# A change to a kernel

A Trainium2 kernel in raw Bass. Each change is traced through the code before it is run; then its result is given, and at the end why.

## The inputs

From the reference program:

~~~python
D_MODEL = 1024
BATCH = 1
SEQ = 256
DEPTH = 1
CHUNK = 64
N_MEM = 256
HEAD_DIM = 64
D_MIX = D_MODEL
FOX_HEADS = D_MIX // 2 // HEAD_DIM
CHK_HEADS = D_MIX // 2 // HEAD_DIM
D_FOX = FOX_HEADS * HEAD_DIM
D_CHK = CHK_HEADS * HEAD_DIM
LEFT_CHUNKS = 8
BAND = (LEFT_CHUNKS + 1) * CHUNK
MAX_REL = 128
N_REL = 2 * MAX_REL + 1
Q_BLOCK = 128
MEM_HEADS = 4
MEM_HEAD_DIM = D_MODEL // MEM_HEADS
D_FF = 4 * D_MODEL
EPS = 1e-6
D_IN = 3 * D_FOX + FOX_HEADS + 3 * D_CHK
GDN_HEAD_K = 128
GDN_HEAD_V = 128
GDN_HEADS = D_MODEL // GDN_HEAD_V
GDN_CONV = 4
GDN_CHUNK = 64
GDN_QK_DIM = GDN_HEADS * GDN_HEAD_K
GDN_V_DIM = GDN_HEADS * GDN_HEAD_V
GDN_CONV_DIM = 2 * GDN_QK_DIM + GDN_V_DIM
ATT_HEAD_DIM = 128
ATT_HEADS = D_MODEL // ATT_HEAD_DIM
ATT_KV_HEADS = 2
ATT_Q_DIM = ATT_HEADS * ATT_HEAD_DIM
ATT_KV_DIM = ATT_KV_HEADS * ATT_HEAD_DIM
IDX_HEADS = 8
IDX_DIM = 64
TOPK_MAX = 256
ROPE_THETA = 500000.0
ROPE_FRACTION = 4
D_FF_2 = 4 * D_MODEL
_drawn_inputs = setup_inputs
def setup_inputs(seed=0):
    out = dict(first_inputs(seed))
    for name, value in second_inputs(seed + 1).items():
        if name != "x":
            out[name + "_2"] = value
    return out
def setup_inputs(seed=0):
    import zlib
    import numpy as np
    out = dict(_drawn_inputs(seed))
    spreads = {}
    factors = {'norm_mix_g_2': 6.238,
     'gdn_norm_g_2': 8.0,
     'q_norm_g_2': 23.12,
     'k_norm_g_2': 22.991,
     'norm_mlp_g_2': 15.334}
    for name, (base, spread) in spreads.items():
        noise = np.random.default_rng([zlib.crc32(name.encode()), seed]).standard_normal(out[name].shape)
        drawn = base * np.exp(spread * noise) if base else spread * noise
        out[name] = __import__('jax').numpy.asarray(drawn.astype(out[name].dtype))
    for name, factor in factors.items():
        out[name] = (out[name] * factor).astype(out[name].dtype)
    return out
~~~

## The kernel

This version passes the check below. Parts that the changes do not touch are left out, as marked.

~~~python
from contextlib import ExitStack
import numpy as np
import concourse.bass as bass
from concourse import mybir
F32 = mybir.dt.float32
F32R = mybir.dt.float32r
ALU = mybir.AluOpType
ACT = mybir.ActivationFunctionType
AX_X = mybir.AxisListType.X
P = 128
S = 256
NT = S // P
# ... lines 13 to 18 stand in the diff
CHUNK, MAX_REL = 64, 128
MH, MD = 4, 256
FF = 4096
GH, GD = 8, 128
AH, AKV, AD = 8, 2, 128
IH, ID = 8, 64
# ... lines 25 to 32 stand in the diff
LEVELS = 7
# ... lines 34 to 51 left out
    for cc, cs, half in ((C_COS, C_SIN, AR), (C_ICOS, C_ISIN, IR)):
# ... lines 53 to 61 left out
V_GAIN, V_NARROW = 0, 8 * KC
# ... lines 63 to 78 left out
def weight_units(w):
    units, of = [], {}
    def rows(name, c0, n, k0, kc):
        return w[name][0, k0 * P:(k0 + kc) * P, c0:c0 + n].rearrange("(c p) n -> p c n", p=P)
    def group(tag, form, name, c0, ncol, kchunks=KC):
        ids = []
        if form == "B":
            for c in range(c0, c0 + ncol, 256):
                ids.append(len(units))
                units.append(dict(form="B", src=rows(name, c, 256, 0, KC), banks=[None]))
        else:
            for c in range(c0, c0 + ncol, 512):
                for k in range(0, kchunks, 4):
# ... lines 92 to 98 stand in the diff
    group("cq", "B", "w_in", O_CQ, 512)
    group("ck", "B", "w_in", O_CK, 512)
    group("cv", "A", "w_in", O_CV, 512)
# ... lines 102 to 110 stand in the diff
    group("aq", "A", "w_in_2", O_AQ, 1024)
    group("qkv", "B", "w_in_2", O_QKV, 3 * D)
    group("z", "A", "w_in_2", O_Z, D)
# ... lines 114 to 125 stand in the diff
            if u["form"] == "A" and bank % 2:
                raise ValueError("pairs of banks are aligned")
# ... lines 128 to 138 left out
    def wait(self, eng, sem, k=1):
        key = (id(eng), id(sem))
        self.seen[key] = self.seen.get(key, 0) + k
        eng.wait_ge(sem, self.seen[key])
def build_program(nc, w, consts, small, rel, out):
    units, of = weight_units(w)
    NU = len(units)
    ctx = ExitStack()
    with ctx:
        def sb(name, shape, dt=F32, at=ctx):
# ... lines 149 to 157 stand in the diff
        xn = sb("xn", [P, NT, D])
        cst = sb("cst", [P, N_CONST])
        sm = sb("sm", [P, N_SMALL])
        gcol = sm[:, V_GAIN:V_NARROW].rearrange("p (j c) -> p j c", c=KC)
# ... lines 162 to 167 left out
        stat = sb("stat", [P, 64])
        rstd = sb("rstd", [P, 64])
# ... lines 170 to 172 left out
        half = sb("half", [P, 32])
        junk = sb("junk", [P, 512])
# ... lines 175 to 188 left out
        mqT = sb("mqT", [P, KC, S], at=r1)
# ... lines 190 to 196 left out
        mem = y
# ... lines 198 to 203 left out
        hid_hi = sb("hid_hi", [P, FF // P, S], F32R, at=r2)
        hid_lo = sb("hid_lo", [P, FF // P, S], F32R, at=r2)
        hid_r = sb("hid_r", [P, 2, 512], at=r2)
        hid_v = sb("hid_v", [P, 2, 512], at=r2)
# ... lines 208 to 260 left out
        acc = [ctx.enter_context(nc.psum_tensor(f"acc{i}", [P, 512], F32)) for i in range(4)]
        aux = [ctx.enter_context(nc.psum_tensor(f"aux{i}", [P, 512], F32)) for i in range(4)]
        w_loaded = [sem(f"w_loaded{i}") for i in range(RAW_SLOTS)]
        w_hi_done, w_lo_done, unit_done = sem("w_hi_done"), sem("w_lo_done"), sem("unit_done")
        tile_done = sem("tile_done")
        acc_free = [sem(f"acc_free{i}") for i in range(4)]
        x_in, id_in, gain_in, mem_in, cst_in, small_in, rel_in, gpost_in = [sem(n) for n in (
            "x_in", "id_in", "gain_in", "mem_in", "cst_in", "small_in", "rel_in", "gpost_in")]
        ss_done, rstd_done, diag_done, nt_tr, nt_hi, nt_lo = [sem(n) for n in (
            "ss_done", "rstd_done", "diag_done", "nt_tr", "nt_hi", "nt_lo")]
        ws_hi_done, ws_lo_done, ws_mm, narrow_copied, narrow_done = [sem(n) for n in (
            "ws_hi_done", "ws_lo_done", "ws_mm", "narrow_copied", "narrow_done")]
        set_done, rel_done = sem("set_done"), sem("rel_done")
# ... lines 274 to 281 stand in the diff
            "set2_done", "ik_done", "rope_i", "iqT_mm", "iqT_copied")]
        idx_mm, idx_relu, idx_acc, aqk_ss, aqk_rms, aqk_scaled, aqk_done, aT_mm, aT_copied = [sem(n) for n in (
            "idx_mm", "idx_relu", "idx_acc", "aqk_ss", "aqk_rms", "aqk_scaled", "aqk_done", "aT_mm", "aT_copied")]
        conv_done, conv2_done, tanh_done, qkv_done = [sem(n) for n in ("conv_done", "conv2_done", "tanh_done", "qkv_done")]
        gate_tanh, tok_mm, tok_copied, tok_sq, tok_ss, tok_rms, tok_done = [sem(n) for n in (
# ... lines 287 to 289 left out
        bt_done, u_done, t_done, y_mm, y_copied, ty_mm, yu_mm = [sem("inv_" + n) for n in (
            "bt", "u", "t", "y_mm", "y_copied", "ty_mm", "yu_mm")]
        r_mm, r_copied, qs_mm, qs_done, o_mm, o_done, o_ss, o_rms, merged_done = [sem("out_" + n) for n in (
            "r_mm", "r_copied", "qs_mm", "qs_done", "o_mm", "o_done", "o_ss", "o_rms", "merged")]
# ... lines 294 to 300 stand in the diff
                act.wait_ge(w_loaded[u % RAW_SLOTS], 16 * (u // RAW_SLOTS + 1))
                if u >= SPLIT_SLOTS:
                    act.wait_ge(unit_done, u - SPLIT_SLOTS + 1)
            cs = slice(0, 2048) if q is None else slice(q * 512, (q + 1) * 512)
            act.activation(w_hi[u % SPLIT_SLOTS][:, cs], w_raw[u % RAW_SLOTS][:, cs], ACT.Copy).then_inc(
                w_hi_done, 4 if q is None else 1)
# ... lines 307 to 313 stand in the diff
            for k in range(KC):
                pe.matmul(o, ws_hi[:, k, cs], h_hi[:, k, :], start=k == 0, stop=False)
# ... lines 316 to 321 left out
        def narrow_tr(pe, n):
            N.wait(pe, narrow_copied)
            for t in range(NT):
                i = pe.transpose(aux[1][:, t * n:(t + 1) * n], narrow[0:n, t * P:(t + 1) * P], cst[0:n, C_ID:C_ID + n])
            i.then_inc(narrow_done, 1)
# ... lines 327 to 333 stand in the diff
                    pe.wait_ge(w_lo_done, 4 * u + (part + 1 if q["form"] == "A" else 2 * part + 2))
            if q["before"] is not None and parts[0] == 0:
# ... lines 336 to 356 stand in the diff
                    cs = slice(kk * 512, (kk + 1) * 512)
                    chunk_ready(k)
                    for t in range(NT):
                        ts = slice(t * P, (t + 1) * P)
# ... lines 361 to 364 left out
            else:
                for part in parts:
# ... lines 367 to 369 left out
                    for k in range(4 * (part % 2), 4 * (part % 2) + 4):
                        cs = slice(k * 256 + m * P, k * 256 + (m + 1) * P)
                        if m == 0:
                            chunk_ready(k)
                        pe.matmul(o, wh[:, cs], hi[:, k, :], start=k == 0, stop=False)
                        pe.matmul(o, wh[:, cs], lo[:, k, :], start=False, stop=False)
# ... lines 376 to 381 stand in the diff
                v -= 1
            return [(b, n + 1) for b, n in zip(q["banks"], units[v]["before"])]
# ... lines 384 to 387 left out
        def nt_act_stats(act, n, src, ready=None):
            for t in range(NT):
                for g in range(2):
                    if ready is not None:
                        ready(g, t)
# ... lines 393 to 420 stand in the diff
        def nt_pe(pe, n, src, banks=range(4)):
            for t in range(NT):
                if GAIN[n] is not None:
                    N.wait(pe, diag_done)
                for j in banks:
                    for kk in range(2):
                        k = 2 * j + kk
                        o, piece = aux[j][:, kk * S + t * P:kk * S + (t + 1) * P], src[:, t, k * P:(k + 1) * P]
# ... lines 429 to 435 left out
        def nt_act(act, n, hi):
            for j in range(4):
                N.wait(act, nt_tr)
                for kk in range(2):
                    k = 2 * j + kk
                    g = 1.0 if GAIN[n] is None else gcol[:, GAIN[n], k:k + 1]
                    act.activation(hi[:, k, :], aux[j][:, kk * S:(kk + 1) * S], ACT.Copy, scale=g).then_inc(nt_hi, 1)
        def nt_dve(dve, n, hi, lo):
            for j in range(4):
                for kk in range(2):
                    k = 2 * j + kk
                    if kk == 0:
                        N.wait(dve, nt_hi, 2)
# ... lines 449 to 454 stand in the diff
        def evac_a(act, u, dsts, scale=1.0):
            act.wait_ge(unit_done, u + 1)
# ... lines 457 to 544 left out
        def dsa_items():
            items = []
            for h in range(AH):
                kv = h // (AH // AKV)
                for t in range(NT):
                    ts, nk = slice(t * P, (t + 1) * P), (t + 1) * P
                    items.append(dict(nk=nk, scale=float(AD) ** -0.5, dv=AD, qk=[(aqT[:, h, ts], akT[:, kv, 0:nk])],
                                      bias=selb[:, t, 0:nk],
                                      v=[av[:, b, kv * AD:(kv + 1) * AD] for b in range(t + 1)],
# ... lines 554 to 610 stand in the diff
        def advance_lo(dve, u, q=None):
            if u + AHEAD < NU:
                unit_lo(dve, u + AHEAD, q)
        EVAC_B = {"fq": (fqT, 0.125), "fk": (fkT, 1.0), "cq": (cqT, 0.125), "ck": (ckT, 1.0), "mk": (mkT, 1.0), "mq": (mqT, 0.0625)}
# ... lines 615 to 618 left out
        def act_group(act, tag):
            for j in range(len(of[tag])):
                advance_hi(act, of[tag][j])
                if j:
                    evacuate(act, tag, j - 1)
            evacuate(act, tag, len(of[tag]) - 1)
        def evacuate(act, tag, j):
            u = of[tag][j]
            if tag in EVAC_B:
                dst, scale = EVAC_B[tag]
                evac_b(act, u, dst[:, 2 * j:2 * j + 2, :], scale)
            elif tag in EVAC_A and units[u]["last"]:
                evac_a(act, u, [EVAC_A[tag][:, t, :] for t in range(NT)])
            elif tag == "mv" and units[u]["last"]:
                g = j // 2
                evac_a(act, u, [mv[:, t, g * 512:(g + 1) * 512] for t in range(NT)])
            elif tag == "iq" and units[u]["last"]:
                evac_a(act, u, [iqk[:, t, 0:IH, :].rearrange("p h d -> p (h d)") for t in range(NT)])
            elif tag == "aq" and units[u]["last"]:
                g = j // 2
                evac_a(act, u, [aqk[:, t, 4 * g:4 * g + 4, :].rearrange("p h d -> p (h d)") for t in range(NT)])
            elif tag == "akv" and units[u]["last"]:
                act.wait_ge(unit_done, u + 1)
                for t in range(NT):
                    b = units[u]["banks"][t]
                    act.activation(aqk[:, t, AH:, :].rearrange("p h d -> p (h d)"), acc[b][:, 0:AKV * AD], ACT.Copy)
                    act.activation(av[:, t, :], acc[b][:, AKV * AD:], ACT.Copy).then_inc(acc_free[b], 1)
# ... lines 646 to 661 left out
        def attention_dve(dve, items, i0, between):
            for i in range(len(items) + 2):
                if i < len(items):
                    at_dve_mask(dve, i0 + i, items[i])
# ... lines 666 to 671 stand in the diff
        g16 = [gate8[:, j, :].rearrange("p (t h) -> p t h", t=NT) for j in range(8)]
        BETA, EG, A_EXP = g16[7], g16[5], gate8[:, 3, 0:8]
        def gates2_act(act):
            N.wait(act, g2_in)
# ... lines 676 to 1177 left out
        def merge_dve(dve, n, g):
# ... lines 1179 to 1184 left out
            dve.drain()
# ... lines 1186 to 1193 stand in the diff
        def wait_added(eng, tag, g, t):
            b, n = released(of[tag][(g + 1) * len(of[tag]) // 2 - 1])[t]
            eng.wait_ge(acc_free[b], n)
# ... lines 1197 to 1203 left out
        def _(sp):
# ... lines 1205 to 1210 left out
            for u in range(NU):
# ... lines 1212 to 1216 left out
                if u == 5:
                    sp.dma_start(relb[:], rel).then_inc(rel_in, 16)
                if u in gpos:
                    name, n = gpos[u]
                    if n:
# ... lines 1222 to 1228 stand in the diff
                for t in range(NT):
                    wait_added(sp, "down", g, t)
                    cs = slice(g * 512, (g + 1) * 512)
                    sp.dma_start(out[t * P:(t + 1) * P, cs], x[:, t, cs]).then_inc(stored, 16)
# ... lines 1233 to 1249 stand in the diff
            aqk_pool(pool)
# ... lines 1251 to 1253 left out
            inv_pool(pool, 0, lambda l: None)
# ... lines 1255 to 1261 stand in the diff
                if g == 0:
# ... lines 1263 to 1300 left out
            act.wait_ge(y_done, len(FOX))
# ... lines 1302 to 1338 stand in the diff
            act_unit(act, "iq", 0)
# ... lines 1340 to 1406 left out
            res_act(act, 1)
# ... lines 1408 to 1424 stand in the diff
        def _(dve):
            dve.memset(half[:], -0.5).then_inc(set_done, 1)
# ... lines 1427 to 1464 left out
            def between(i):
# ... lines 1466 to 1468 left out
                if i == len(FOX) // 2 + 3:
                    nt_dve_diag(dve, "y", 0)
# ... lines 1471 to 1514 stand in the diff
            gates2_dve_in(dve)
# ... lines 1516 to 1585 left out
# ... lines 1586 to 1625 stand in the diff
            mm("fq", fresh=True)
# ... lines 1627 to 1639 left out
            pe.wait_ge(gate_ct, 1)
# ... lines 1641 to 1647 stand in the diff
                if i // 4 < len(MEMU):
# ... lines 1649 to 1653 left out
# ... lines 1654 to 1673 stand in the diff
            mm("iq", 1)
# ... lines 1675 to 1718 left out
# ... lines 1719 to 1729 stand in the diff
# ... lines 1730 to 1744 left out
~~~

## The check

Each version is built for the chip and then run in the instruction-level simulator with its race detector on. The run must end, and the outputs must be finite and agree with the reference within bounds. A version can fail by a data race, a semaphore race, a deadlock, NaN or inf, wrong values, a read of memory that it has not written, or a refusal by the build. The simulator fills memory that was never written with NaN and refuses most reads of bytes that still belong to an earlier tile.

## Change 1, to the kernel above

~~~diff
--- before.py
+++ after.py
@@ -13,6 +13,7 @@
 D = 1024
 KC = D // P
 EPS = 1e-6
+ROOT_D = 1.0 / 32
 NEG = -1e30
 FH, FD = 8, 64
 DFOX = FH * FD
@@ -25,8 +26,8 @@
 TOPK = 64
 ROPE_THETA = 500000.0
 AR, IR = AD // 8, ID // 8
-RAW_SLOTS = 3
-SPLIT_SLOTS = 2
+RAW_SLOTS = 4
+SPLIT_SLOTS = 3
 AHEAD = SPLIT_SLOTS - 1
 C_ID, C_CAUSAL, C_ZERO, C_SEL, C_DMASK = 0, 128, 384, 640, 648
 C_LEVEL = C_DMASK + P
@@ -92,7 +93,7 @@
                     ids.append(len(units))
                     units.append(dict(form="A", src=rows(name, c, 512, k, 4), k0=k, first=k == 0,
                                       last=k == kchunks - 4, banks=[None, None]))
-        of[tag] = ids
+        of[tag] = of.get(tag, []) + ids
     group("fq", "B", "w_in", O_FQ, 512)
     group("fk", "B", "w_in", O_FK, 512)
     group("fv", "A", "w_in", O_FV, 512)
@@ -102,9 +103,11 @@
     group("mk", "B", "w_mk", 0, D)
     group("mv", "A", "w_mv", 0, D)
     group("out", "A", "w_out", 0, D)
-    group("mq", "B", "w_mq", 0, D)
+    group("mq", "A", "w_mq", 0, 512)
+    group("mq", "B", "w_mq", 512, 512)
     group("mo", "A", "w_mo", 0, D)
-    group("ff1", "B", "w_ff1", 0, FF)
+    group("ff1", "A", "w_ff1", 0, 512)
+    group("ff1", "B", "w_ff1", 512, FF - 512)
     group("ff2", "A", "w_ff2", 0, D, FF // P)
     group("akv", "A", "w_in_2", O_AKV, 512)
     group("iq", "A", "w_in_2", O_IQ, 512)
@@ -114,12 +117,9 @@
     group("ga", "A", "w_in_2", O_GA, D)
     group("gb", "A", "w_in_2", O_GB, D)
     group("out2", "A", "w_out_2", 0, D)
-    group("up", "B", "w_mlp_up_2", 0, FF)
+    group("up", "A", "w_mlp_up_2", 0, 512)
+    group("up", "B", "w_mlp_up_2", 512, FF - 512)
     group("down", "A", "w_mlp_down_2", 0, D, FF // P)
-    for u in units:
-        u["tiles"] = False
-    for tag in ("out", "mo", "ff2", "out2", "down"):
-        units[of[tag][-1]]["tiles"] = True
     bank, uses = 0, [0] * 4
     for u in units:
         if u["form"] == "B" or u["first"]:
@@ -149,9 +149,11 @@
             return at.enter_context(nc.sbuf_tensor("s_" + name, shape, dt))
         def sem(name):
             return ctx.enter_context(nc.semaphore(name))
-        w_raw = [sb(f"w_raw{i}", [P, 2048]) for i in range(RAW_SLOTS)]
+        r0 = ExitStack()
+        w_raw = [sb(f"w_raw{i}", [P, 2048], at=r0) for i in range(RAW_SLOTS)]
+        r0.close()
+        w_lo = [sb(f"w_lo{i}", [P, 2048], F32R) for i in range(RAW_SLOTS)]
         w_hi = [sb(f"w_hi{i}", [P, 2048], F32R) for i in range(SPLIT_SLOTS)]
-        w_lo = [sb(f"w_lo{i}", [P, 2048], F32R) for i in range(SPLIT_SLOTS)]
         h_hi = sb("h_hi", [P, KC, S], F32R)
         h_lo = sb("h_lo", [P, KC, S], F32R)
         x = sb("x", [P, NT, D])
@@ -274,8 +276,9 @@
         gate_v, gate_a, gate_tr, gate_ct, sel_done = [sem(n) for n in ("gate_v", "gate_a", "gate_tr", "gate_ct", "sel_done")]
         sc_done, l_done, p_done, pt_done, ptc_done, pv_done, rinv_done, y_done = [sem(n) for n in (
             "sc_done", "l_done", "p_done", "pt_done", "ptc_done", "pv_done", "rinv_done", "y_done")]
-        x_done, relu_done, hid_hi_done, hid_lo_done = [sem(n) for n in (
-            "x_done", "relu_done", "hid_hi_done", "hid_lo_done")]
+        x_done, relu_done, hid_tr, hid_hi_done, hid_lo_done = [sem(n) for n in (
+            "x_done", "relu_done", "hid_tr", "hid_hi_done", "hid_lo_done")]
+        mq_tr, mq_copied = sem("mq_tr"), sem("mq_copied")
         stored = sem("stored")
         g2_in, g2_a, g2_g, g2_tr, g2_ct, g2_sel, g2_tm, g2_eg = [sem("g2_" + n) for n in ("in", "a", "g", "tr", "ct", "sel", "tm", "eg")]
         set2_done, ik_done, rope_i, iqT_mm, iqT_copied = [sem(n) for n in (
@@ -294,7 +297,6 @@
         def ident():
             return cst[:, C_ID:C_ID + P]
         N = Count()
-        SS_AFTER = {"p_out": 16, "p_mo": 24, "p_ff2": 32}
         GAIN = {"mem": 0, "mix": 1, "y": 2, "mpre": 3, "memo": None, "ff": 4, "mix2": 5, "merged": None, "mlp2": 6}
         def unit_hi(act, u, q=None):
             if not q:
@@ -307,7 +309,7 @@
         def unit_lo(dve, u, q=None):
             dve.wait_ge(w_hi_done, 4 * u + (4 if q is None else q + 1))
             cs = slice(0, 2048) if q is None else slice(q * 512, (q + 1) * 512)
-            dve.tensor_tensor(w_lo[u % SPLIT_SLOTS][:, cs], w_raw[u % RAW_SLOTS][:, cs], w_hi[u % SPLIT_SLOTS][:, cs].bitcast(F32),
+            dve.tensor_tensor(w_lo[u % RAW_SLOTS][:, cs], w_raw[u % RAW_SLOTS][:, cs], w_hi[u % SPLIT_SLOTS][:, cs].bitcast(F32),
                               ALU.subtract).then_inc(w_lo_done, 4 if q is None else 1)
         def narrow_mm(pe, c0, n):
             o, cs = aux[0][0:n, 0:S], slice(c0, c0 + n)
@@ -327,7 +329,7 @@
         def unit_mm(pe, u, hi, lo, fresh=None, parts=range(4)):
             def chunk_ready(k):
                 if fresh is not None:
-                    pe.wait_ge(nt_lo, KC * fresh + k + 1)
+                    pe.wait_ge(nt_lo, fresh + k + 1)
             q = units[u]
             def split_ready(part):
                 if q["form"] == "A" or part < 2:
@@ -336,21 +338,8 @@
                 for b, n in zip(q["banks"], q["before"]):
                     if n:
                         pe.wait_ge(acc_free[b], n)
-            wh, wl = w_hi[u % SPLIT_SLOTS], w_lo[u % SPLIT_SLOTS]
-            if q["tiles"]:
-                for t in range(NT):
-                    o, ts = acc[q["banks"][t]][:], slice(t * P, (t + 1) * P)
-                    for kk in range(4):
-                        k, cs = q["k0"] + kk, slice(kk * 512, (kk + 1) * 512)
-                        if t == 0:
-                            split_ready(kk)
-                            chunk_ready(k)
-                        pe.matmul(o, hi[:, k, ts], wh[:, cs], start=False, stop=False)
-                        pe.matmul(o, hi[:, k, ts], wl[:, cs], start=False, stop=False)
-                        i = pe.matmul(o, lo[:, k, ts], wh[:, cs], start=False, stop=kk == 3)
-                    if t == 0:
-                        i.then_inc(tile_done, 1)
-            elif q["form"] == "A":
+            wh, wl = w_hi[u % SPLIT_SLOTS], w_lo[u % RAW_SLOTS]
+            if q["form"] == "A":
                 for kk in parts:
                     split_ready(kk)
                     k = q["k0"] + kk
@@ -376,6 +365,32 @@
                         i = pe.matmul(o, wl[:, cs], hi[:, k, :], start=False, stop=k == KC - 1)
             if parts[-1] == 3:
                 i.then_inc(unit_done, 1)
+        def pair_mm(pe, u, hi, lo, fresh=None, before_t=None):
+            q = units[u]
+            if q["before"] is not None:
+                for b, n in zip(q["banks"], q["before"]):
+                    if n:
+                        pe.wait_ge(acc_free[b], n)
+            for t in range(NT):
+                if before_t is not None:
+                    before_t(t)
+                o, ts = acc[q["banks"][t]][:], slice(t * P, (t + 1) * P)
+                for v in (u, u + 1):
+                    r = units[v]
+                    wh, wl = w_hi[v % SPLIT_SLOTS], w_lo[v % RAW_SLOTS]
+                    for kk in range(4):
+                        k, cs = r["k0"] + kk, slice(kk * 512, (kk + 1) * 512)
+                        if t == 0:
+                            pe.wait_ge(w_lo_done, 4 * v + kk + 1)
+                        if fresh is not None:
+                            pe.wait_ge(nt_lo, fresh + KC * t + k + 1)
+                        pe.matmul(o, hi[:, k, ts], wh[:, cs], start=r["first"] and kk == 0, stop=False)
+                        pe.matmul(o, hi[:, k, ts], wl[:, cs], start=False, stop=False)
+                        i = pe.matmul(o, lo[:, k, ts], wh[:, cs], start=False, stop=r["last"] and kk == 3)
+                    if t == NT - 1:
+                        i.then_inc(unit_done, 1)
+                if t == 0:
+                    i.then_inc(tile_done, 1)
         def released(u):
             q, v = units[u], u
             while units[v]["before"] is None:
@@ -393,28 +408,32 @@
                     square(act, n, g, t, src[:, t, g * 512:(g + 1) * 512])
         def square(act, n, g, t, piece):
             c = 4 * NCOL[n] + 2 * g + t
-            act.activation(junk[:], piece, ACT.Square, accum_out=stat[:, c:c + 1]).then_inc(ss_done, 1)
+            s = 1.0 if n == "y" else ROOT_D
+            act.activation(junk[:], piece, ACT.Square, scale=s, accum_out=stat[:, c:c + 1]).then_inc(ss_done, 1)
             N.wait(act, ss_done)
         NCOL = {"mem": 0, "mix": 1, "y": 2, "mpre": 3, "ff": 4, "mix2": 5, "mlp2": 6, "p_out": 7, "p_mo": 8, "p_ff2": 9}
-        def rstd_pool(pool, n, behind=False):
-            pool.wait_ge(set_done, 1)
-            for t in range(NT):
-                c = 4 * NCOL[n] + t
-                N.wait(pool, ss_done, (3, 1)[t] if behind else 2)
-                pool.tensor_tensor(stat[:, c:c + 1], stat[:, c:c + 1], stat[:, c + 2:c + 3], ALU.add)
-                pool.drain()
-                pool.tensor_scalar(stat[:, c:c + 1], stat[:, c:c + 1], 1.0 / D, EPS, ALU.mult, ALU.add)
-                pool.drain()
-                pool.tensor_tensor(rstd[:, c:c + 1], stat[:, c:c + 1], half[:, 0:1], ALU.pow).then_inc(rstd_done, 1)
+        SQUARES = [(n, g, t) for n in ("mix", "mem") for t in range(NT) for g in range(2)]
+        SQUARES += [("y", g, t) for g in range(2) for t in range(NT)]
+        for post, pre in (("p_out", "mpre"), ("p_mo", "ff"), ("p_ff2", "mix2")):
+            SQUARES += [(post, 0, 0), (post, 0, 1), (post, 1, 0), (pre, 0, 0), (pre, 1, 0), (post, 1, 1), (pre, 0, 1), (pre, 1, 1)]
+        SQUARES += [("mlp2", g, t) for g in range(2) for t in range(NT)]
+        def squares_until(n, g, t):
+            return SQUARES.index((n, g, t)) + 1
+        def rstd_pool(pool, n, t):
+            c = 4 * NCOL[n] + t
+            pool.wait_ge(ss_done, squares_until(n, 1, t))
+            pool.tensor_scalar(stat[:, c:c + 1], stat[:, c:c + 1], stat[:, c + 2:c + 3], EPS, ALU.add, ALU.add)
+            pool.drain()
+            pool.tensor_tensor(rstd[:, c:c + 1], stat[:, c:c + 1], half[:, 0:1], ALU.pow).then_inc(rstd_done, 1)
         def rstd_y_pool(pool, g):
             c = 4 * NCOL["y"] + 2 * g
-            N.wait(pool, ss_done, 2)
+            pool.wait_ge(ss_done, squares_until("y", g, 1))
             pool.tensor_scalar(stat[:, c:c + 2], stat[:, c:c + 2], 1.0 / 512, EPS, ALU.mult, ALU.add)
             pool.drain()
             pool.tensor_tensor(rstd[:, c:c + 2], stat[:, c:c + 2], half[:, 0:2], ALU.pow).then_inc(rstd_done, 2)
         diag = xn[:, 0, 0:512].rearrange("p (j s) -> p j s", j=4)
-        def nt_dve_diag(dve, n, g=0):
-            for t in range(NT):
+        def nt_dve_diag(dve, n, g=0, tiles=range(NT)):
+            for t in tiles:
                 N.wait(dve, rstd_done)
                 c = 4 * NCOL[n] + 2 * g + t
                 dve.tensor_scalar(diag[:, 2 * g + t, :], ident(), rstd[:, c:c + 1], None, ALU.mult).then_inc(diag_done, 1)
@@ -449,6 +468,25 @@
                     g = 1.0 if GAIN[n] is None else gcol[:, GAIN[n], k:k + 1]
                     dve.scalar_tensor_tensor(lo[:, k, :], aux[j][:, kk * S:(kk + 1) * S], g, hi[:, k, :].bitcast(F32),
                                              ALU.mult, ALU.subtract).then_inc(nt_lo, 1)
+        def nt_tile_pe(pe, src, t):
+            N.wait(pe, diag_done)
+            for j in range(2):
+                for kk in range(4):
+                    k = 4 * j + kk
+                    i = pe.matmul(aux[2 * t + j][:, kk * P:(kk + 1) * P], src[:, t, k * P:(k + 1) * P], diag[:, t, :], start=True, stop=True)
+                i.then_inc(nt_tr, 1)
+        def nt_tile_act(act, n, hi, t, chunks):
+            for k in chunks:
+                if k % 4 == 0:
+                    N.wait(act, nt_tr)
+                act.activation(hi[:, k, t * P:(t + 1) * P], aux[2 * t + k // 4][:, (k % 4) * P:(k % 4 + 1) * P], ACT.Copy,
+                               scale=gcol[:, GAIN[n], k:k + 1]).then_inc(nt_hi, 1)
+        def nt_tile_dve(dve, n, hi, lo, t, chunks):
+            for k in chunks:
+                N.wait(dve, nt_hi)
+                ts = slice(t * P, (t + 1) * P)
+                dve.scalar_tensor_tensor(lo[:, k, ts], aux[2 * t + k // 4][:, (k % 4) * P:(k % 4 + 1) * P], gcol[:, GAIN[n], k:k + 1],
+                                         hi[:, k, ts].bitcast(F32), ALU.mult, ALU.subtract).then_inc(nt_lo, 1)
         def evac_b(act, u, dst, scale=1.0):
             act.wait_ge(unit_done, u + 1)
             act.activation(dst, acc[units[u]["banks"][0]][:], ACT.Copy, scale=scale).then_inc(acc_free[units[u]["banks"][0]], 1)
@@ -554,57 +592,136 @@
                                       out=xn[:, t, h * AD:(h + 1) * AD]))
             return items
         DSA = dsa_items()
-        TILE_FIRST = ["out", "mo", "ff2", "out2", "down"]
+        PAIRS = [of[tag][j] for tag, j in (("out", -2), ("mq", 0), ("mo", -2), ("ff1", 0), ("ff2", -2), ("akv", 0), ("out2", -2),
+                                           ("up", 0), ("down", -2))]
+        def wait_tile(eng, u, t):
+            if t == 0:
+                eng.wait_ge(tile_done, PAIRS.index(u) + 1)
+            else:
+                eng.wait_ge(unit_done, u + 2)
         def half_unit(tag, g):
             return of[tag][(g + 1) * len(of[tag]) // 2 - 1]
         def wait_piece(eng, tag, g, t):
-            if g == 1 and t == 0:
-                eng.wait_ge(tile_done, TILE_FIRST.index(tag) + 1)
+            if g == 1:
+                wait_tile(eng, of[tag][-2], t)
             else:
                 eng.wait_ge(unit_done, half_unit(tag, g) + 1)
-        def post_stats(act, n, tag, g):
-            for t in range(NT):
+        def post_stats(act, n, tag, g, tiles=range(NT)):
+            for t in tiles:
                 wait_piece(act, tag, g, t)
                 square(act, n, g, t, acc[units[half_unit(tag, g)]["banks"][t]][:])
         def post_gain(dve, n, tag, n_load, g, t):
             dve.wait_ge(gpost_in, 16 * n_load)
             wait_piece(dve, tag, g, t)
-            dve.wait_ge(ss_done, SS_AFTER[n] - 3 + 2 * g + t)
+            dve.wait_ge(ss_done, squares_until(n, g, t))
             b, cs = units[half_unit(tag, g)]["banks"][t], slice(g * 512, (g + 1) * 512)
             dve.tensor_tensor(xn[:, t, cs], acc[b][:], gpost[:, cs], ALU.mult).then_inc(acc_free[b], 1)
-        def post_add(dve, n, tag, n_load):
-            for t in range(NT):
-                post_gain(dve, n, tag, n_load, 1, t)
-                N.wait(dve, rstd_done)
-                dve.drain()
+        def post_add(dve, n, t):
+            N.wait(dve, rstd_done)
+            dve.drain()
+            for g in range(2):
+                c, cs = 4 * NCOL[n] + t, slice(g * 512, (g + 1) * 512)
+                dve.scalar_tensor_tensor(x[:, t, cs], xn[:, t, cs], rstd[:, c:c + 1], x[:, t, cs],
+                                         ALU.mult, ALU.add).then_inc(x_done, 1)
+        def turn_act(act, tag, post, pre, hi):
+            last = of[tag][-1]
+            for u in of[tag][:-2]:
+                advance_hi(act, u)
+            post_stats(act, post, tag, 0)
+            advance_hi(act, last - 1)
+            for t in range(NT):
+                post_stats(act, post, tag, 1, [t])
+                if t:
+                    nt_tile_act(act, pre, hi, 0, range(4))
+                    for q in (2, 3):
+                        advance_hi(act, last, q)
+                    nt_tile_act(act, pre, hi, 0, range(4, KC))
                 for g in range(2):
-                    c, cs = 4 * NCOL[n] + t, slice(g * 512, (g + 1) * 512)
-                    dve.scalar_tensor_tensor(x[:, t, cs], xn[:, t, cs], rstd[:, c:c + 1], x[:, t, cs],
-                                             ALU.mult, ALU.add).then_inc(x_done, 1)
+                    N.wait(act, x_done)
+                    square(act, pre, g, t, x[:, t, g * 512:(g + 1) * 512])
+                if t == 0:
+                    for q in (0, 1):
+                        advance_hi(act, last, q)
+            nt_tile_act(act, pre, hi, 1, range(KC))
+        def turn_dve(dve, tag, post, pre, n_load, hi, lo):
+            last = of[tag][-1]
+            for u in of[tag][:-2]:
+                advance_lo(dve, u)
+            for t in range(NT):
+                post_gain(dve, post, tag, n_load, 0, t)
+            advance_lo(dve, last - 1)
+            post_gain(dve, post, tag, n_load, 1, 0)
+            post_add(dve, post, 0)
+            nt_dve_diag(dve, pre, 0, [0])
+            for q in (0, 1):
+                advance_lo(dve, last, q)
+            post_gain(dve, post, tag, n_load, 1, 1)
+            nt_tile_dve(dve, pre, hi, lo, 0, range(4))
+            post_add(dve, post, 1)
+            for q in (2, 3):
+                advance_lo(dve, last, q)
+            nt_tile_dve(dve, pre, hi, lo, 0, range(4, KC))
+            nt_dve_diag(dve, pre, 0, [1])
+            nt_tile_dve(dve, pre, hi, lo, 1, range(KC))
         def wait_read(eng, u):
             for b, n in released(u):
                 eng.wait_ge(acc_free[b], n)
         HB = {"ff1": 0, "up": 16}
+        def hid_bank(tag, j):
+            return acc[units[of[tag][j]]["banks"][0]] if j >= NT else acc[units[of[tag][0]]["banks"][j]]
         def hid_act_relu(act, tag, j):
             u = of[tag][j]
-            act.wait_ge(unit_done, u + 1)
-            if j >= 2:
+            if j < NT:
+                wait_tile(act, of[tag][0], j)
+            else:
+                act.wait_ge(unit_done, u + 1)
                 wait_read(act, u - 2)
-            act.activation(hid_r[:, j % 2, :], acc[units[u]["banks"][0]][:], ACT.Relu).then_inc(relu_done, 1)
+            act.activation(hid_r[:, j % 2, :], hid_bank(tag, j)[:], ACT.Relu).then_inc(relu_done, 1)
         def hid_dve_sq(dve, tag, j):
-            u = of[tag][j]
             N.wait(dve, relu_done)
             if j >= 2:
                 dve.wait_ge(hid_lo_done, HB[tag] + j - 1)
-            b = units[u]["banks"][0]
-            dve.scalar_tensor_tensor(hid_v[:, j % 2, :], acc[b][:], 0.0, hid_r[:, j % 2, :], ALU.max, ALU.mult).then_inc(acc_free[b], 1)
+            b = units[of[tag][j]]["banks"][0] if j >= NT else units[of[tag][0]]["banks"][j]
+            dve.scalar_tensor_tensor(hid_v[:, j % 2, :], hid_bank(tag, j)[:], 0.0, hid_r[:, j % 2, :], ALU.max, ALU.mult).then_inc(acc_free[b], 1)
+        def hid_tr_pe(pe, tag):
+            for t in range(NT):
+                b, n = released(of[tag][0])[t]
+                pe.wait_ge(acc_free[b], n)
+                for c in range(4):
+                    i = pe.transpose(aux[t][:, c * P:(c + 1) * P], hid_v[:, t, c * P:(c + 1) * P], ident())
+                i.then_inc(hid_tr, 1)
         def hid_act_hi(act, tag, j):
-            wait_read(act, of[tag][j])
-            act.activation(hid_hi[:, 2 * j:2 * j + 2, :], hid_v[:, j % 2, :], ACT.Copy).then_inc(hid_hi_done, 1)
+            if j < NT:
+                N.wait(act, hid_tr)
+                act.activation(hid_hi[:, 0:4, j * P:(j + 1) * P], aux[j][:].rearrange("p (c s) -> p c s", c=4), ACT.Copy).then_inc(hid_hi_done, 1)
+            else:
+                wait_read(act, of[tag][j])
+                act.activation(hid_hi[:, 2 * j:2 * j + 2, :], hid_v[:, j % 2, :], ACT.Copy).then_inc(hid_hi_done, 1)
         def hid_dve_lo(dve, tag, j):
             N.wait(dve, hid_hi_done)
-            dve.tensor_tensor(hid_lo[:, 2 * j:2 * j + 2, :], hid_v[:, j % 2, :], hid_hi[:, 2 * j:2 * j + 2, :].bitcast(F32),
-                              ALU.subtract).then_inc(hid_lo_done, 1)
+            if j < NT:
+                ts = slice(j * P, (j + 1) * P)
+                dve.tensor_tensor(hid_lo[:, 0:4, ts], aux[j][:].rearrange("p (c s) -> p c s", c=4), hid_hi[:, 0:4, ts].bitcast(F32),
+                                  ALU.subtract).then_inc(hid_lo_done, 1)
+            else:
+                dve.tensor_tensor(hid_lo[:, 2 * j:2 * j + 2, :], hid_v[:, j % 2, :], hid_hi[:, 2 * j:2 * j + 2, :].bitcast(F32),
+                                  ALU.subtract).then_inc(hid_lo_done, 1)
+        def hidden_act(act, tag):
+            for j in range(16 + 2):
+                if 1 <= j <= 16:
+                    hid_act_relu(act, tag, j - 1)
+                if j < 16:
+                    advance_hi(act, of[tag][j])
+                if j >= 2:
+                    hid_act_hi(act, tag, j - 2)
+        def hidden_dve(dve, tag):
+            for j in range(16 + 2):
+                if 1 <= j <= 16:
+                    hid_dve_sq(dve, tag, j - 1)
+                if j < 16:
+                    advance_lo(dve, of[tag][j])
+                if j >= 2:
+                    hid_dve_lo(dve, tag, j - 2)
         def advance_hi(act, u, q=None):
             if u + AHEAD < NU:
                 unit_hi(act, u + AHEAD, q)
@@ -666,6 +783,23 @@
                 if i >= 2:
                     at_dve_copy(dve, i0 + i - 2, items[i - 2])
                 between(i)
+        mq_tok = y[:, :, 0:512]
+        def mq_act_tile(act, t):
+            u = of["mq"][0]
+            wait_tile(act, u, t)
+            b = units[u]["banks"][t]
+            act.activation(mq_tok[:, t, :], acc[b][:], ACT.Copy, scale=0.0625).then_inc(acc_free[b], 1)
+        def mq_pe_tr(pe):
+            for t in range(NT):
+                b, n = released(of["mq"][0])[t]
+                pe.wait_ge(acc_free[b], n)
+                for c in range(4):
+                    i = pe.transpose(aux[t][:, c * P:(c + 1) * P], mq_tok[:, t, c * P:(c + 1) * P], ident())
+                i.then_inc(mq_tr, 1)
+        def mq_act_tr(act):
+            for t in range(NT):
+                act.wait_ge(mq_tr, t + 1)
+                act.activation(mqT[:, 0:4, t * P:(t + 1) * P], aux[t][:].rearrange("p (c s) -> p c s", c=4), ACT.Copy).then_inc(mq_copied, 1)
         MEMU = [("mk", j) for j in range(4)] + [("mv", j) for j in range(4)]
         def both(ap, n=NT):
             return ap.unsqueeze(1).broadcast_to([ap.shape[0], n] + list(ap.shape[1:]))
@@ -1186,8 +1320,8 @@
             cs = slice(g * 512, (g + 1) * 512)
             dve.scalar_tensor_tensor(xn[:, n, cs], xn[:, n, cs], 0.5, vb[:, n, 4 * g:4 * g + 4, :].rearrange("p h d -> p (h d)"),
                                      ALU.mult, ALU.add).then_inc(merged_done, 1)
-        def plain_add(dve, tag, g):
-            for t in range(NT):
+        def plain_add(dve, tag, g, tiles=range(NT)):
+            for t in tiles:
                 wait_piece(dve, tag, g, t)
                 b, cs = units[half_unit(tag, g)]["banks"][t], slice(g * 512, (g + 1) * 512)
                 dve.tensor_tensor(x[:, t, cs], x[:, t, cs], acc[b][:], ALU.add).then_inc(acc_free[b], 1)
@@ -1222,7 +1356,7 @@
                         sp.wait_ge(x_done, n)
                     sp.dma_start(gpost[:], w[name].broadcast_to([P, D])).then_inc(gpost_in, 16)
                 if u >= RAW_SLOTS:
-                    sp.wait_ge(w_lo_done, 4 * (u - RAW_SLOTS + 1))
+                    sp.wait_ge(unit_done, u - RAW_SLOTS + 1)
                 dst = w_raw[u % RAW_SLOTS][:].rearrange("p (c n) -> p c n", c=units[u]["src"].shape[1])
                 sp.dma_start(dst, units[u]["src"]).then_inc(w_loaded[u % RAW_SLOTS], 16)
             for g in range(2):
@@ -1233,17 +1367,20 @@
             sp.wait_ge(stored, 16 * 2 * NT)
         @block.gpsimd
         def _(pool):
-            rstd_pool(pool, "mix")
-            rstd_pool(pool, "mem")
+            pool.wait_ge(set_done, 1)
+            for n in ("mix", "mem"):
+                for t in range(NT):
+                    rstd_pool(pool, n, t)
             pool.wait_ge(gate_ct, 4)
             pool.wait_ge(cst_in, 16)
             pool.tensor_tensor(sel_l[:], sel_a[:].unsqueeze(1).broadcast_to([104, 8, S]),
                                cst[0:104, C_SEL:C_SEL + 8].unsqueeze(2).broadcast_to([104, 8, S]), ALU.mult).then_inc(sel_done, 1)
             rstd_y_pool(pool, 0)
             rstd_y_pool(pool, 1)
-            for n in ("p_out", "mpre", "p_mo", "ff", "p_ff2"):
-                rstd_pool(pool, n, behind=n.startswith("p_"))
-            rstd_pool(pool, "mix2")
+            for post, pre in (("p_out", "mpre"), ("p_mo", "ff"), ("p_ff2", "mix2")):
+                for t in range(NT):
+                    rstd_pool(pool, post, t)
+                    rstd_pool(pool, pre, t)
             gates2_pool(pool)
             conv_pool(pool, 0)
             conv_pool(pool, 1)
@@ -1255,7 +1392,8 @@
             inv_pool(pool, 1, lambda l: merge_pool(pool, 0, l - 3) if l in (3, 4) else None)
             merge_pool(pool, 1, 0)
             merge_pool(pool, 1, 1)
-            rstd_pool(pool, "mlp2")
+            for t in range(NT):
+                rstd_pool(pool, "mlp2", t)
         @block.scalar
         def _(act):
             def x_piece(g, t):
@@ -1302,37 +1440,21 @@
             for t in range(NT):
                 square(act, "y", 1, t, y[:, t, 512:D])
             nt_act(act, "y", h_hi)
-            for u in of["out"]:
-                if u == of["out"][-1]:
-                    post_stats(act, "p_out", "out", 0)
-                advance_hi(act, u)
-            post_stats(act, "p_out", "out", 1)
-            nt_act_stats(act, "mpre", x, lambda g, t: N.wait(act, x_done))
-            nt_act(act, "mpre", h_hi)
-            act_group(act, "mq")
+            turn_act(act, "out", "p_out", "mpre", h_hi)
+            advance_hi(act, of["mq"][0])
+            mq_act_tile(act, 0)
+            advance_hi(act, of["mq"][1])
+            mq_act_tile(act, 1)
+            advance_hi(act, of["mq"][2])
+            mq_act_tr(act)
+            evacuate(act, "mq", 2)
+            advance_hi(act, of["mq"][3])
+            evacuate(act, "mq", 3)
             attention_act(act, MEM, I_MEM, lambda i: None)
             nt_act(act, "memo", h_hi)
-            for u in of["mo"]:
-                if u == of["mo"][-1]:
-                    post_stats(act, "p_mo", "mo", 0)
-                advance_hi(act, u)
-            post_stats(act, "p_mo", "mo", 1)
-            nt_act_stats(act, "ff", x, lambda g, t: N.wait(act, x_done))
-            nt_act(act, "ff", h_hi)
-            for j in range(16 + 2):
-                if j < 16:
-                    advance_hi(act, of["ff1"][j])
-                if 1 <= j <= 16:
-                    hid_act_relu(act, "ff1", j - 1)
-                if j >= 2:
-                    hid_act_hi(act, "ff1", j - 2)
-            for u in of["ff2"]:
-                if u == of["ff2"][-1]:
-                    post_stats(act, "p_ff2", "ff2", 0)
-                advance_hi(act, u)
-            post_stats(act, "p_ff2", "ff2", 1)
-            nt_act_stats(act, "mix2", x, lambda g, t: N.wait(act, x_done))
-            nt_act(act, "mix2", h_hi)
+            turn_act(act, "mo", "p_mo", "ff", h_hi)
+            hidden_act(act, "ff1")
+            turn_act(act, "ff2", "p_ff2", "mix2", h_hi)
             act_unit(act, "akv", 0)
             act_unit(act, "akv", 1)
             narrow_act(act, 88)
@@ -1408,17 +1530,22 @@
             for g in range(2):
                 merge_act(act, 1, g)
             nt_act(act, "merged", h_hi)
-            for u in of["out2"]:
+            for u in of["out2"][:-1]:
                 advance_hi(act, u)
-            nt_act_stats(act, "mlp2", x, lambda g, t: wait_added(act, "out2", g, t))
-            nt_act(act, "mlp2", h_hi)
-            for j in range(16 + 2):
-                if j < 16:
-                    advance_hi(act, of["up"][j])
-                if 1 <= j <= 16:
-                    hid_act_relu(act, "up", j - 1)
-                if j >= 2:
-                    hid_act_hi(act, "up", j - 2)
+            for t in range(NT):
+                wait_added(act, "out2", 0, t)
+                square(act, "mlp2", 0, t, x[:, t, 0:512])
+            wait_added(act, "out2", 1, 0)
+            square(act, "mlp2", 1, 0, x[:, 0, 512:D])
+            for q in (0, 1):
+                advance_hi(act, of["out2"][-1], q)
+            wait_added(act, "out2", 1, 1)
+            square(act, "mlp2", 1, 1, x[:, 1, 512:D])
+            nt_tile_act(act, "mlp2", h_hi, 0, range(KC))
+            for q in (2, 3):
+                advance_hi(act, of["out2"][-1], q)
+            nt_tile_act(act, "mlp2", h_hi, 1, range(KC))
+            hidden_act(act, "up")
             for u in of["down"]:
                 advance_hi(act, u)
         @block.vector
@@ -1471,44 +1598,17 @@
             attention_dve(dve, FOX, 0, between)
             nt_dve_diag(dve, "y", 1)
             nt_dve(dve, "y", h_hi, h_lo)
-            for u in of["out"]:
-                if u == of["out"][-1]:
-                    for t in range(NT):
-                        post_gain(dve, "p_out", "out", 1, 0, t)
-                advance_lo(dve, u)
-            post_add(dve, "p_out", "out", 1)
-            nt_dve_diag(dve, "mpre")
-            nt_dve(dve, "mpre", h_hi, h_lo)
+            turn_dve(dve, "out", "p_out", "mpre", 1, h_hi, h_lo)
             for u in of["mq"]:
                 advance_lo(dve, u)
             attention_dve(dve, MEM, I_MEM, lambda i: None)
             nt_dve(dve, "memo", h_hi, h_lo)
-            for u in of["mo"]:
-                if u == of["mo"][-1]:
-                    for t in range(NT):
-                        post_gain(dve, "p_mo", "mo", 2, 0, t)
-                advance_lo(dve, u)
-            post_add(dve, "p_mo", "mo", 2)
-            nt_dve_diag(dve, "ff")
-            nt_dve(dve, "ff", h_hi, h_lo)
-            for j in range(16 + 2):
-                if j < 16:
-                    advance_lo(dve, of["ff1"][j])
-                if 1 <= j <= 16:
-                    hid_dve_sq(dve, "ff1", j - 1)
-                if j >= 2:
-                    hid_dve_lo(dve, "ff1", j - 2)
-            for u in of["ff2"]:
-                if u == of["ff2"][-1]:
-                    for t in range(NT):
-                        post_gain(dve, "p_ff2", "ff2", 3, 0, t)
-                advance_lo(dve, u)
-            post_add(dve, "p_ff2", "ff2", 3)
+            turn_dve(dve, "mo", "p_mo", "ff", 2, h_hi, h_lo)
+            hidden_dve(dve, "ff1")
+            turn_dve(dve, "ff2", "p_ff2", "mix2", 3, h_hi, h_lo)
             dve.memset(cin[:, :, :, 0:3], 0.0)
             dve.tensor_scalar(conv_h[:], sm[:, V_CONV:].rearrange("p (c k) -> p c k", k=4), 0.5, None, ALU.mult)
             dve.tensor_scalar(gq4[:], ghead[:, 2, :], 0.25, None, ALU.mult).then_inc(set2_done, 1)
-            nt_dve_diag(dve, "mix2")
-            nt_dve(dve, "mix2", h_hi, h_lo)
             advance_lo(dve, of["akv"][0])
             advance_lo(dve, of["akv"][1])
             advance_lo(dve, of["iq"][0])
@@ -1586,40 +1686,51 @@
             for g in range(2):
                 merge_dve(dve, 1, g)
             nt_dve(dve, "merged", h_hi, h_lo)
-            for u in of["out2"]:
-                if u == of["out2"][-1]:
-                    plain_add(dve, "out2", 0)
+            for u in of["out2"][:-2]:
                 advance_lo(dve, u)
-            plain_add(dve, "out2", 1)
-            nt_dve_diag(dve, "mlp2")
-            nt_dve(dve, "mlp2", h_hi, h_lo)
-            for j in range(16 + 2):
-                if j < 16:
-                    advance_lo(dve, of["up"][j])
-                if 1 <= j <= 16:
-                    hid_dve_sq(dve, "up", j - 1)
-                if j >= 2:
-                    hid_dve_lo(dve, "up", j - 2)
-            for u in of["down"]:
-                if u == of["down"][-1]:
-                    plain_add(dve, "down", 0)
+            plain_add(dve, "out2", 0)
+            advance_lo(dve, of["out2"][-2])
+            plain_add(dve, "out2", 1, [0])
+            nt_dve_diag(dve, "mlp2", 0, [0])
+            for q in (0, 1):
+                advance_lo(dve, of["out2"][-1], q)
+            plain_add(dve, "out2", 1, [1])
+            nt_tile_dve(dve, "mlp2", h_hi, h_lo, 0, range(4))
+            nt_dve_diag(dve, "mlp2", 0, [1])
+            nt_tile_dve(dve, "mlp2", h_hi, h_lo, 0, range(4, KC))
+            for q in (2, 3):
+                advance_lo(dve, of["out2"][-1], q)
+            nt_tile_dve(dve, "mlp2", h_hi, h_lo, 1, range(KC))
+            hidden_dve(dve, "up")
+            for u in of["down"][:-1]:
                 advance_lo(dve, u)
+            plain_add(dve, "down", 0)
+            advance_lo(dve, of["down"][-1])
             plain_add(dve, "down", 1)
         @block.tensor
         def _(pe):
-            nt_count = [0]
+            normed = [0]
             def nt(n, src):
                 nt_pe(pe, n, src)
-                nt_count[0] += 1
+                normed[0] += KC
             def mm(tag, *js, hi=h_hi, lo=h_lo, fresh=False, parts=range(4)):
                 for j in js or range(len(of[tag])):
                     first = fresh and j < (2 if units[of[tag][j]]["form"] == "A" else 1)
-                    unit_mm(pe, of[tag][j], hi, lo, nt_count[0] - 1 if first else None, parts)
-            def hidden_mm(tag, base):
-                for j in range(len(of[tag])):
+                    unit_mm(pe, of[tag][j], hi, lo, normed[0] - KC if first else None, parts)
+            def hidden_mm(tag):
+                for j in range(len(of[tag]) - 2):
                     if j < len(of[tag]) // 2:
-                        pe.wait_ge(hid_lo_done, base + 2 * j + 2)
+                        pe.wait_ge(hid_lo_done, HB["ff1" if tag == "ff2" else "up"] + 2 * j + 2)
                     mm(tag, j, hi=hid_hi, lo=hid_lo)
+                pair_mm(pe, of[tag][-2], hid_hi, hid_lo)
+            def head_mm(tag):
+                pair_mm(pe, of[tag][0], h_hi, h_lo, normed[0], lambda t: nt_tile_pe(pe, x, t))
+                normed[0] += NT * KC
+            def hidden_head(tag):
+                head_mm(tag)
+                mm(tag, 2)
+                hid_tr_pe(pe, tag)
+                mm(tag, *range(3, len(of[tag])))
             pe.wait_ge(x_in, 16 * NT)
             pe.wait_ge(id_in, 16)
             nt("mix", x)
@@ -1641,7 +1752,7 @@
             pe.wait_ge(mem_in, 16)
             nt("mem", mem)
             mm("cv")
-            pe.wait_ge(nt_lo, KC * nt_count[0])
+            pe.wait_ge(nt_lo, normed[0])
             pe.wait_ge(sel_done, 1)
             pe.wait_ge(cst_in, 16)
             def between(i):
@@ -1654,20 +1765,23 @@
             nt_pe(pe, "y", y, (0, 1))
             pe.wait_ge(y_done, len(FOX))
             nt_pe(pe, "y", y, (2, 3))
-            nt_count[0] += 1
-            mm("out", fresh=True)
-            nt("mpre", x)
-            mm("mq", fresh=True)
+            normed[0] += KC
+            mm("out", 0, 1, fresh=True)
+            pair_mm(pe, of["out"][-2], h_hi, h_lo)
+            head_mm("mq")
+            mm("mq", 2)
+            mq_pe_tr(pe)
+            mm("mq", 3)
             wait_copied(pe, "mq")
+            pe.wait_ge(mq_copied, NT)
             attention_pe(pe, MEM, I_MEM, lambda i: None)
             pe.wait_ge(y_done, len(FOX) + len(MEM))
             nt("memo", y)
-            mm("mo", fresh=True)
-            nt("ff", x)
-            mm("ff1", fresh=True)
-            hidden_mm("ff2", 0)
-            nt("mix2", x)
-            mm("akv", fresh=True)
+            mm("mo", 0, 1, fresh=True)
+            pair_mm(pe, of["mo"][-2], h_hi, h_lo)
+            hidden_head("ff1")
+            hidden_mm("ff2")
+            head_mm("akv")
             narrow_mm(pe, 8, 88)
             mm("iq", 0)
             narrow_tr(pe, 88)
@@ -1719,11 +1833,11 @@
             for g in range(2):
                 pe.wait_ge(merged_done, NT + g + 1)
                 nt_pe(pe, "merged", xn, (2 * g, 2 * g + 1))
-            nt_count[0] += 1
-            mm("out2", fresh=True)
-            nt("mlp2", x)
-            mm("up", fresh=True)
-            hidden_mm("down", 16)
+            normed[0] += KC
+            mm("out2", 0, 1, fresh=True)
+            pair_mm(pe, of["out2"][-2], h_hi, h_lo)
+            hidden_head("up")
+            hidden_mm("down")
 _STREAMED = ["x", "mem", "w_in", "w_mk", "w_mv", "w_out", "w_mq", "w_mo", "w_ff1", "w_ff2", "g_mix_post", "g_mem_post",
              "g_ff_post", "w_in_2", "w_out_2", "w_mlp_up_2", "w_mlp_down_2"]
 def kernel(**inputs):
~~~

### Trace

1. The hunks in order.
- `ROOT_D = 1/32`; `RAW_SLOTS` 3→4, `SPLIT_SLOTS` 2→3, so `AHEAD` = 2.
- `of[tag]` appends; `mq`, `ff1`, `up` begin with two A units; the `tiles` flag goes.
- `w_raw` moves into stack `r0`, which closes at once; four `w_lo` tensors are then allocated; `w_hi` has three.
- New semaphores `hid_tr`, `mq_tr`, `mq_copied`; `SS_AFTER` gives way to `SQUARES`.
- `unit_lo` and `unit_mm` index `w_lo` by `RAW_SLOTS`; `nt_lo` waits use absolute counts.
- `pair_mm`: two A units, tile by tile, into `acc`.
- `square` scales by `ROOT_D`; `rstd_pool` runs per tile with two adds.
- `nt_tile_*` use `aux[2t+j]`, `h_hi`, `h_lo`.
- `PAIRS`, `turn_act`, `turn_dve`, `hid_*` with transposes into `aux[t]`; `mq_tok = y[:, :, 0:512]`.
- SP waits on `unit_done` before refilling; engine programs are reordered.

2. Aliasing of `w_raw` and `w_lo`. After `r0.close()` the four `w_lo` tensors, 8 KiB per partition each, take the freed bytes if the allocator reuses them. The SP wait `unit_done >= u - 4 + 1` covers that: unit 4 loads slot 0 only after PE has finished unit 0, the last reader of `w_lo[0]`. The DMA writes under the name `w_raw`, and ACT reads under that name. `unit_lo` reads `w_raw[s][:, cs]` and writes `w_lo[s][:, cs]` over the identical range, after `w_hi_done` says ACT has read it. Does the read of `w_raw` meet bytes that belong to `w_lo`? In each quarter the last write before the read is the DMA under `w_raw`; PE then reads bytes last written under `w_lo`. If the slot order were permuted, `w_lo[i]` would overwrite another raw slot; the allocator's order is not printed. The passing code's `at=r1`, `at=r2` stacks point to the same mechanism, though their close lines are left out. Space: before 3+2+2 = 7 slots of 8 KiB; after 4+3 = 7 when aliased.

3. Ring progress. `unit_hi(u)` waits `unit_done >= u - 2` (units up to u-3 done). In `pair_mm(u)`, PE needs units u and u+1 split; `hi(u+1)` needs unit u-2 done, which holds. `hi(u+2)` needs u-1. `hi(u+3)` needs unit u, which increments only at `t == NT - 1`. Load u+4 needs unit u.

4. Turn "out", units o0..o3, then m0..m3. ACT: `advance_hi(o0)`→hi(o2), hi(o3), stats g=0 (`unit_done >= o1+1`), `advance_hi(o2)`→hi(m0) needing o1. At t=0 it waits `tile_done`, squares, waits `x_done`, then `advance_hi(last, 0)`→hi(m1), needing o2 done. PE's pair has no `before_t` and no bank wait from ACT at t=1, so o2 finishes unaided. At t=1 `wait_tile` asks `unit_done >= o2+2`, both units. `nt_tile_act` tile 0 needs `nt_tr`, which PE gives after `diag_done` tile 0; DVE gives that before any `advance_lo(last, q)`. Quarters 2,3 are written with no `unit_done` wait, but they follow quarter 0's wait on the in-order ACT queue.

5. `head_mm("mq")` at t=0. Bank wait first: m0 takes the pair of banks o0 used, freed by `post_gain` g=0 early in `turn_dve`. PE needs `w_lo_done >= 4*m0+1..4` (from `advance_lo(last-1)`), `nt_lo >= normed+1..4`, then m1 quarter 0 with chunk 4. DVE order: q0,q1, `post_gain(1,1)`, chunks 0-3, `post_add(1)`, q2,q3, chunks 4-7, diag 1, tile 1. `post_add(1)` needs rstd of (post, t=1); pool waits `squares_until(post,1,1)`, which ACT issues before `nt_tile_act`. No cycle. `nt_lo` counts tile 0 chunks 0-7, then tile 1, matching `fresh + KC*t + k + 1`.

6. `SQUARES` against ACT's order: post(0,0), post(0,1), post(1,0), pre(0,0), pre(1,0), post(1,1), pre(0,1), pre(1,1): equal. mlp2: (0,0),(0,1),(1,0),(1,1): equal. Pool's `rstd_done` order post0, pre0, post1, pre1 equals DVE's `post_add(0)`, diag 0, `post_add(1)`, diag 1. Sum of (x/32)² is sum/1024, so the mean is kept. Column `c+2` is group 1 of the same tile. `tensor_scalar` on GpSimd now takes an SBUF pointer and an immediate; no PSUM operand appears.

7. `diag = xn[:, 0, 0:512]` against `xn` as post buffer. diag 0 writes columns 0:128 of tile 0 after `post_add(0)` read them; between lies `N.wait(dve, rstd_done)` for pre tile 0, which follows ACT squares that waited both `x_done`. That chain orders it. diag 1 writes 128:256, disjoint from what PE reads for tile 0. `post_gain(1,1)` writes tile 1, and the `dve.drain()` in `post_add` sits between it and its reader.

8. PSUM banks in `nt_tile`. Tile 0 uses `aux[0]`, `aux[1]`; tile 1 uses `aux[2]`, `aux[3]`. ACT reads chunk k from `aux[2t + k//4]` at columns `(k%4)*128`. `nt_tile_dve` runs `N.wait(dve, nt_hi)` once per chunk, one increment each. So DVE may read chunk 0 in `aux[0]` as soon as `nt_hi` counts chunk 0, while ACT goes straight on to chunks 1, 2, 3 of the same `aux[0]`, all 128 partitions. Does anything hold them apart? ACT's only wait is `nt_tr` at `k % 4 == 0`. The passing `nt_dve` waits `N.wait(dve, nt_hi, 2)` at `kk == 0`, so it starts a bank only when ACT has left it; the new function drops that property. The Trainium skill, page "PSUM — Partial Sum Buffer", states that a ScalarE read and a VectorE read of one bank and quadrant collide even at disjoint columns, with wrong data for the readers. First occurrence in turn "out": DVE reaches `nt_tile_dve(..., 0, range(4))` after `post_gain(1,1)`, which waits only for square (post,1,1); ACT's next work is exactly chunks 0-3. DVE chunk 0 and ACT chunks 1-3 are unordered, and in time they overlap. The same holds for chunks 4-7 in `aux[1]`, for tile 1, and for all four turns.

9. Remaining places.
- `post_gain` reads `acc` after the square of that piece through `squares_until`; `hid_dve_sq` after `relu_done`; both ordered.
- `mq_pe_tr` writes `aux[0]`, `aux[1]` after PE waited `nt_lo` for all chunks; `mq_act_tr` waits `mq_tr`; attention waits `mq_copied >= 2`. `evacuate(mq, 2)` fills chunks 4:6, unit 3 fills 6:8.
- `hid`: j=0 relu waits `tile_done`; `hid_r[:, 0]` at j=2 waits `released(u-2)`, both banks. ACT order relu0, relu1, hi-copy 0, relu2; PE runs unit 2, then transposes needing squares 0 and 1. `hid_dve_sq(2)` waits `hid_lo_done >= HB+1`, issued earlier on DVE. `hidden_mm` j=0 asks 2, both tiles.
- The `cin` memset now follows `turn_dve`, after the last `ff2` pair; no new hazard is visible.
- `wait_copied` and `act_unit` are left out.

10. Weighing. Counts and wait chains close with no deadlock. The `w_raw`/`w_lo` aliasing could be refused as another tensor's bytes at the very first unit, but the printed reads each follow a write under the same name. The fault that the printed lines show on every schedule is step 8: unordered ACT and DVE reads of one `aux` bank in `nt_tile_act` and `nt_tile_dve`, first met in the "out" turn. The forecast is a PSUM bank conflict reported as a data race.

Verdict before the run: it fails with a data race (chance of passing: 30 in 100).

### Result

The version failed with a data race.

~~~text
PsumBankConflict: PSUM bank conflict (core 0): DVE READ(aux0) and the earlier Activation READ(aux0) both use PSUM bank 4, partitions 0-31, and nothing orders them: the earlier instruction is Activation instruction #185 and engine DVE is only synchronized with Activation instructions through #182.
Prior Instruction I-1109 : ACT Activation out=[dt.float32r@s_h_hi_set+768:[[2048, 128], [1, 128]]] in=[dt.float32@aux0_set+384:[[512, 128], [1, 128]], 0, dt.float32@s_sm_set+27:[[1336, 128], [1, 1]], 0] func=ActivationFunctionType.Copy  update:S[nt_hi]++1
Current Instruction I-2869 : DVE TensorScalarPtr wait:S[nt_hi]>=25 out=[dt.float32r@s_h_lo_set:[[2048, 128], [1, 128]]] in=[dt.float32@aux0_set:[[512, 128], [1, 128]], dt.float32@s_sm_set+24:[[1336, 128], [1, 1]], dt.float32@s_h_hi_set:[[2048, 128], [1, 128]]] op0=AluOpType.mult reverse0=False op1=AluOpType.subtract reverse1=False apply_transpose=False is_tensor_scalar_addr=False is_scalar_tensor_tensor=True is_tensor_tensor_scan=False negate_second_output=False  update:S[nt_lo]++1
~~~

## Trying a fix

Step 8 found this fault. DVE's `nt_hi>=25` is 24 earlier chunks plus chunk 0, Activation #182; Activation #185, chunk 3, still reads `aux0`, bank 4. DVE must wait for all four of a bank's chunks, as `nt_dve` waits for its two.

~~~diff
--- before.py
+++ after.py
@@ -484,5 +484,6 @@
         def nt_tile_dve(dve, n, hi, lo, t, chunks):
             for k in chunks:
-                N.wait(dve, nt_hi)
+                if k % 4 == 0:
+                    N.wait(dve, nt_hi, 4)
                 ts = slice(t * P, (t + 1) * P)
                 dve.scalar_tensor_tensor(lo[:, k, ts], aux[2 * t + k // 4][:, (k % 4) * P:(k % 4 + 1) * P], gcol[:, GAIN[n], k:k + 1],
~~~

Every chunk range passed to `nt_tile_dve` covers whole banks, so each bank now starts at `nt_hi` 28, 32 and so on, after ACT's last read there. The total per norm stays 16. ACT issues each group of four without needing DVE in between, so no cycle appears. `hid_dve_lo` already follows a single whole-bank ACT read. The remaining risk is a later fault in the left-out lines, such as the SP loads. Chance of passing: 80 in 100.

The patched version passed the check.

The pass confirms that waiting for a bank's four ACT reads is enough in the simulator; the patched version was not run on a chip. The patch cures the fault: DVE now enters a bank after ACT's last read there. It gives up DVE's work in that bank beside ACT's remaining chunks, while work in different banks may still overlap.

## Why change 1 failed

The rule stands in the Trainium skill, page "PSUM — Partial Sum Buffer", and the message agrees with it: two engines must not access one bank and quadrant at once, even two reads of disjoint columns. Before the change, `nt_dve` counted both of a bank's chunks before its first read.

By that page, overlapping reads on a chip would raise `PSUM_COLLISION`, end the run with status 1004 and give the readers mostly wrong data (not run).

The trace in hindsight. Step 8 decided it, with the real cause, bank and place; the reported pair lies among those it named.

Step 8 holds one false phrase: `post_gain(1,1)` "waits only for square (post,1,1)". It has three waits: `gpost_in`, `unit_done` through `wait_piece`, and `ss_done`. None orders the `aux0` reads. Its "in time they overlap" is not shown by the run; the message shows only missing order. Step 1's line that `square` scales by `ROOT_D` is too broad: for `"y"` the scale is 1.0.

Step 2 left the allocator's reuse and slot order open; step 5 took the banks of m0 from lines that are not printed in full; step 9 had `wait_copied` and `act_unit` left out. The patched version leaves the `w_raw`/`w_lo` aliasing and the `cin` memset untouched and passes, which settles those doubts for the simulator only.

To carry over. When a change repacks chunks into PSUM banks that two engines use, check that every access by one engine is ordered before or after each access by the other to the same bank and quadrant. This includes two reads and disjoint columns. A wait for the one chunk that is needed does not order the first engine's later accesses to that bank.
